# A change to a kernel

A Trainium2 kernel in raw Bass. Each change is traced through the code before it is run; then its result is given, and at the end why.

## The inputs

From the reference program:

~~~python
D_MODEL = 1024
BATCH = 1
SEQ = 512
DEPTH = 2
CHUNK = 64
MEM_LEN = 256
EPS = 1e-6
SC_DIM = 512
SC_WIDTH = 3
SSM_HEADS = 16
SSM_HEAD_DIM = 64
SSM_INNER = SSM_HEADS * SSM_HEAD_DIM
SSM_GROUPS = 2
SSM_STATE = 128
SSM_CONV = 4
SSM_CONV_DIM = SSM_INNER + 2 * SSM_GROUPS * SSM_STATE
GDN_HEADS = 8
GDN_DK = 128
GDN_DV = 128
GDN_CONV = 4
GDN_QK = GDN_HEADS * GDN_DK
GDN_V = GDN_HEADS * GDN_DV
SB_HEADS = 8
SB_HEAD_DIM = 64
SB_DIM = SB_HEADS * SB_HEAD_DIM
SB_BLOCK = 128
XA_HEADS = 4
XA_HEAD_DIM = D_MODEL // XA_HEADS
MOE_GROUPS = 4
MOE_EXPERTS_PER_GROUP = 8
MOE_EXPERTS = MOE_GROUPS * MOE_EXPERTS_PER_GROUP
MOE_TOPK = 2
MOE_FF = 512
MOE_BLOCK = 128
EVEN_SPLITS = (SC_DIM, 2 * SC_DIM, 3 * SC_DIM, 3 * SC_DIM + SSM_INNER, 3 * SC_DIM + SSM_INNER + SSM_CONV_DIM)
EVEN_IN = 3 * SC_DIM + SSM_INNER + SSM_CONV_DIM + SSM_HEADS
EVEN_MIX = SC_DIM + SSM_INNER
GDN_QKV = 2 * GDN_QK + GDN_V
ODD_IN = GDN_QKV + GDN_V + 2 * GDN_HEADS + 3 * SB_DIM
~~~

The reference program's inputs, by name, type and shape:

~~~text
x: float32 [1, 512, 1024]
mem: float32 [1, 256, 1024]
mem_norm: float32 [1024]
final_norm: float32 [1024]
norm_mix: float32 [2, 1024]
norm_xa: float32 [2, 1024]
norm_ffn: float32 [2, 1024]
xa_wq: float32 [2, 1024, 1024]
xa_wk: float32 [2, 1024, 1024]
xa_wv: float32 [2, 1024, 1024]
xa_wo: float32 [2, 1024, 1024]
moe_w_group: float32 [2, 1024, 4]
moe_b_group: float32 [2, 4]
moe_w_expert: float32 [2, 1024, 32]
moe_b_expert: float32 [2, 32]
moe_w_gate: float32 [2, 32, 1024, 512]
moe_w_up: float32 [2, 32, 1024, 512]
moe_w_down: float32 [2, 32, 512, 1024]
ev_w_in: float32 [1, 1024, 4112]
ev_sc_conv: float32 [1, 3, 512]
ev_ssm_conv_w: float32 [1, 4, 1536]
ev_ssm_conv_b: float32 [1, 1536]
ev_ssm_dt_bias: float32 [1, 16]
ev_ssm_a_log: float32 [1, 16]
ev_ssm_d: float32 [1, 16]
ev_ssm_norm: float32 [1, 1024]
ev_w_out: float32 [1, 1536, 1024]
od_w_in: float32 [1, 1024, 5648]
od_gdn_conv: float32 [1, 4, 3072]
od_gdn_dt_bias: float32 [1, 8]
od_gdn_a_log: float32 [1, 8]
od_gdn_norm: float32 [1, 128]
od_w_out: float32 [1, 1536, 1024]
~~~

## The kernel

This version passes the check below. Parts that the changes do not touch are left out, as marked.

~~~python
from contextlib import ExitStack
import numpy as np
import concourse.bass as bass
from concourse import mybir
F32, I32 = mybir.dt.float32, mybir.dt.int32
ALU = mybir.AluOpType
ACT = mybir.ActivationFunctionType
AX = mybir.AxisListType
P = 128
D = 1024
KD = D // P
SEQ = 512
NT = SEQ // P
# ... lines 14 to 17 left out
SSM_H, SSM_P, SSM_G, SSM_N = 16, 64, 2, 128
SSM_INNER = SSM_H * SSM_P
XBC = SSM_INNER + 2 * SSM_G * SSM_N
GH, GDK = 8, 128
# ... lines 22 to 32 left out
def constant_columns():
    r = np.arange(P)
    a, b = r[:, None], r[None, :]
    cols = {
        "ident": a == b,
        "upper": a <= b,
# ... lines 39 to 41 left out
        "ones": np.ones((P, P)),
# ... lines 43 to 55 left out
    at, parts, where = 0, [], {}
# ... lines 57 to 72 left out
def small_columns(i):
# ... lines 74 to 82 left out
    ab0 = 4 * GH * GDK
    cols["w_ab"] = weight_tiles(i["od_w_in"][0][:, ab0:ab0 + 2 * GH])
# ... lines 85 to 96 left out
class Ring:
    def __init__(self, banks, full, free):
        self.banks, self.full, self.free = banks, full, free
        self.filled = self.emptied = 0
    def fill(self):
        n = self.filled
        self.filled += 1
        return self.banks[n % len(self.banks)], n + 1
    def empty(self):
        n = self.emptied
        self.emptied += 1
        return self.banks[n % len(self.banks)], n + 1
    def all(self):
        return self.stored(self.filled)
    def stored(self, n):
        return n + len(self.banks)
# ... lines 113 to 122 left out
        self.slots, self.full, self.free = slots, full, free
# ... lines 124 to 145 left out
        self.arena = sb("arena", 20992)
# ... lines 147 to 150 left out
        self.R = Ring(self.banks[4:], self.sem("dve_bank_full"), self.sem("dve_bank_free"))
# ... lines 152 to 164 left out
    def c(self, name):
        at, n = self.cwhere[name]
        return self.constbuf[:, at:at + n]
    def s(self, name):
        at, n = self.swhere[name]
        return self.smallbuf[:, at:at + n]
    def at(self, off, n, **dims):
        v = self.arena[:, off:off + n]
        if dims:
            names = list(dims)
            v = v.rearrange(f"p ({' '.join(names)} x) -> p {' '.join(names)} x", **dims)
        return v
# ... lines 177 to 180 left out
class Norm:
# ... lines 182 to 235 left out
    def pe(self, pe):
        k = self.k
        for i in range(self.n):
            pe.wait_ge(self.hn, self.hn0 + i + 1)
            for half in range(2):
                bank, free = k.R.fill()
# ... lines 242 to 258 left out
class CrossAttention:
# ... lines 260 to 287 left out
    def pe(self, pe):
        k = self.k
        pe.wait_ge(k.R.free, k.R.all())
        for n in range(2):
# ... lines 292 to 294 left out
            for pair in range(2):
                bank, free = k.A.fill()
# ... lines 297 to 307 left out
        for n in range(2):
# ... lines 309 to 311 left out
            for m in range(4):
                bank, free = k.A.fill()
# ... lines 314 to 321 left out
        for i in range(NT):
            for hp in range(2):
                bank, free = k.A.fill()
# ... lines 325 to 331 left out
        for n in range(2):
# ... lines 333 to 335 left out
            for j in range(NM):
                bank, free = k.A.fill()
# ... lines 338 to 347 left out
        def weighted(hh):
            pe.wait_ge(k.R.free, pt_done[hh])
            pe.wait_ge(k.A.free, v_stored)
            for c in range(2):
                bank, free = k.A.fill()
# ... lines 353 to 358 left out
        for hh in range(XH):
            for j in range(NM):
                bank, free = k.R.fill()
# ... lines 362 to 372 left out
    def act(self, act):
# ... lines 374 to 387 left out
        for i in range(NT):
            for hp in range(2):
                bank, full = k.A.empty()
                act.wait_ge(self.mx, self.mx0 + 2 * i + hp + 1)
                for s in range(2):
                    hh = 2 * hp + s
                    ins = act.activation(self.prob[:, i, hh, :], bank[:, s * MEM:(s + 1) * MEM], ACT.Exp,
# ... lines 395 to 429 left out
    def normalise(self, dve, i):
        k = self.k
        dve.wait_ge(k.A.free, k.A.stored(self.a0 + 12 + 2 * i + 2))
# ... lines 433 to 440 left out
        slot, full, free = k.W.load()
# ... lines 442 to 451 left out
        slot, full, free = own.load()
# ... lines 453 to 459 left out
def project_rows(k, pe, tiles, between=None):
    blocks = [k.W.take() for _ in range(len(tiles) // 4)]
    for _, full, got in blocks:
        pe.wait_ge(full, got)
    for i in range(NT):
        for n in range(2):
            bank, free = k.R.fill()
# ... lines 467 to 505 left out
class Moe:
    DVE_STEPS = 1
    def __init__(self, k, l):
# ... lines 509 to 512 left out
        self.S = k.at(8192, 512, i=NT)
# ... lines 514 to 522 left out
        self.tmp = 14080
# ... lines 524 to 558 left out
    def further(self, eng, body, before=None, after=None):
# ... lines 560 to 615 left out
    def gate_up(self, pe, sg, g, wait, w, alone=False, free_first=False):
# ... lines 617 to 632 left out
    def down(self, pe, sg, g, wait, w, alone=False):
# ... lines 634 to 705 left out
    def pe(self, pe):
        k, sg = self.k, self.main
        self.norm.pe(pe)
        bank, free = k.R.fill()
        pe.wait_ge(k.R.free, free)
        pe.wait_ge(k.R.free, k.R.stored(k.R.filled - 1))
# ... lines 712 to 717 left out
        bank, free = k.R.fill()
        pe.wait_ge(k.R.free, free)
        pe.wait_ge(self.routed, self.routed0 + 1)
        for i in range(NT + 1):
            for j in range(min(i + 1, NT)):
                mm = pe.matmul(bank[:, i * NE:(i + 1) * NE], k.c("supper") if j == i else k.c("ones"),
# ... lines 724 to 763 left out
    def act(self, act):
# ... lines 765 to 768 left out
        act.activation(t["gexp"], t["gdiff"], ACT.Exp).then_inc(self.rexpd, 1)
        act.wait_ge(self.rexp, self.rexp0 + 2)
        act.activation(t["eexp"], t["ediff"], ACT.Exp).then_inc(self.rexpd, 1)
# ... lines 772 to 785 left out
    def route_tiles(self):
        k, at, out = self.k, self.tmp, {}
# ... lines 788 to 831 left out
    def route(self, dve):
        k, t, link = self.k, self.route_tiles(), self.k.dlink
        logits = t["logits"]
        bank, full = k.R.empty()
# ... lines 836 to 839 left out
        dve.wait_ge(k.R.free, k.R.stored(k.R.emptied))
        groups, experts = logits[:, :, 0:NG], logits[:, :, NG:NG + NE]
        link(dve.tensor_reduce(t["gmax"], groups, AX.X, ALU.max))
        dve.tensor_tensor(t["gdiff"], groups, spread(t["gmax"], NG), ALU.subtract).then_inc(self.rexp, 1)
# ... lines 844 to 852 left out
        dve.tensor_tensor(t["ediff"], t["m2"], t["m1"], ALU.subtract).then_inc(self.rexp, 1)
# ... lines 854 to 874 left out
        dve.sem_inc(self.routed, 1)
        bank, full = k.R.empty()
# ... lines 877 to 888 left out
        dve.sem_inc(k.R.free, 1)
# ... lines 890 to 916 left out
        self.further(dve, again, after=lambda: dve.drain().then_inc(self.more_done, 1))
# ... lines 918 to 955 left out
class Even:
# ... lines 957 to 960 left out
    def __init__(self, k):
# ... lines 962 to 983 left out
        (self.dt, self.adt, self.cum, self.ecum, self.tot, self.etot, self.toend, self.dte, self.t0,
         self.t1) = [small(j) for j in range(10)]
        self.ea = k.at(9984, 16)
# ... lines 987 to 1008 left out
    def pool(self, pool):
# ... lines 1010 to 1012 left out
        pool.wait_ge(k.R.free, k.R.stored(self.chunk_r(0)))
        upper = k.c("upper").unsqueeze(1).broadcast_to([P, 4, P])
        for i in range(NT):
# ... lines 1016 to 1018 left out
            def segment(hb):
# ... lines 1020 to 1022 left out
                pool.tensor_tensor(self.G[:, n % 2, :].rearrange("p (h t) -> p h t", h=4), upper,
# ... lines 1024 to 1034 left out
        self.memory.load(pool, k.R.free, k.R.stored(self.r0 + self.R_JOBS - 8 - MemoryRows.R_JOBS))
    def chunk_r(self, i):
        return self.r0 + 8 + 8 + 10 + 2 + 3 * i + 2 * max(i - 1, 0) + 2 * min(i, NT - 1)
    def pe(self, pe):
# ... lines 1039 to 1041 left out
        pe.sem_inc(k.W.free, len(self.PLACES))
        pe.wait_ge(k.R.free, k.R.all())
        def project(ring, w, m):
            bank, free = ring.fill()
# ... lines 1046 to 1060 left out
        def turned(m):
            pe.wait_ge(self.silu, m + 1)
            bank, free = k.R.fill()
# ... lines 1064 to 1068 left out
        bank, free = k.R.fill()
# ... lines 1070 to 1076 left out
        for m in range(12):
# ... lines 1078 to 1080 left out
            if m == 1:
                bank, free = k.R.fill()
# ... lines 1083 to 1085 left out
                pe.matmul(bank[:, 0:64], k.c("upper"), adt, start=True, stop=True)
                pe.matmul(bank[:, 64:128], k.c("ones"), adt, start=True, stop=True).then_inc(k.R.full, 1)
# ... lines 1088 to 1092 left out
        def z_rows(i, n):
            bank, free = k.A.fill()
# ... lines 1095 to 1100 left out
        for i in range(NT):
            tok = slice(i * P, (i + 1) * P)
            bank, free = k.R.fill()
# ... lines 1104 to 1109 left out
            def segment(hb):
                n = 4 * i + hb
                bank, free = k.A.fill()
# ... lines 1113 to 1126 left out
            if i:
                pe.wait_ge(self.state_ready, 2 * i)
                for g in range(SSM_G):
                    bank, free = k.R.fill()
# ... lines 1131 to 1135 left out
            bank, free = k.R.fill()
# ... lines 1137 to 1143 left out
            bank, free = k.R.fill()
# ... lines 1145 to 1148 left out
            if i < NT - 1:
                for g in range(SSM_G):
                    bank, free = k.R.fill()
# ... lines 1152 to 1155 left out
        for i in range(NT):
            pe.wait_ge(self.normed, i + 1)
            for half in range(2):
                bank, free = k.R.fill()
# ... lines 1160 to 1169 left out
    def act(self, act):
        k = self.k
        self.norm.act(act)
        for m in range(4):
            bank, full = k.A.empty()
            act.wait_ge(k.A.full, full)
            if m >= 2:
                act.wait_ge(k.R.free, k.R.stored(self.r0 + 8 + 2 * (m - 2) + 1))
# ... lines 1178 to 1185 left out
        act.activation(self.ea, k.s("a_log"), ACT.Exp).then_inc(self.dte_out, 1)
# ... lines 1187 to 1189 left out
        for m in range(12):
            if m == 3:
                act.wait_ge(self.cexp, 1)
                act.activation(self.ecum, self.cum, ACT.Exp).then_inc(self.dte_out, 1)
                act.activation(self.etot, self.tot, ACT.Exp).then_inc(self.dte_out, 1)
                act.wait_ge(self.cexp, 2)
                act.activation(self.toend, self.t1, ACT.Exp).then_inc(self.dte_out, 1)
# ... lines 1197 to 1210 left out
        def gate(i):
            act.wait_ge(k.A.free, k.A.stored(k.A.emptied))
            act.activation(self.z(i), self.z(i), ACT.Silu).then_inc(self.z_ready, 1)
        for i in range(NT):
# ... lines 1215 to 1217 left out
            for hb in range(4):
                bank, full = k.A.empty()
                act.wait_ge(k.A.full, full)
                act.activation(self.E[:, hb % 2, :], bank, ACT.Exp).then_inc(k.A.free, 1)
# ... lines 1222 to 1235 left out
    def dve(self, dve):
        k = self.k
        link = k.dlink
# ... lines 1239 to 1243 left out
        for m in range(4):
# ... lines 1245 to 1247 left out
            dve.wait_ge(k.A.free, k.A.stored(self.a0 + m + 1))
            dve.tensor_tensor(self.pad3[:, b, 2:2 + SEQ], self.cg[:, b, :], bank, ALU.mult).then_inc(k.R.free, 1)
            dve.wait_ge(k.R.free, k.R.stored(k.R.emptied))
# ... lines 1251 to 1263 left out
        bank, full = k.R.empty()
# ... lines 1265 to 1268 left out
        dve.wait_ge(k.R.free, k.R.stored(k.R.emptied))
        dve.sem_inc(self.dte_in, 1)
        dve.wait_ge(self.dte_out, 4)
        link(dve.scalar_tensor_tensor(self.dt, self.dt, 0.0, self.t0, ALU.max, ALU.add))
        ea = self.ea.unsqueeze(1).broadcast_to([P, NT, SSM_H])
        dve.scalar_tensor_tensor(self.adt, self.dt, -1.0, ea, ALU.mult, ALU.mult).then_inc(self.dt_first, 1)
        for m in range(12):
            dve.wait_ge(k.A.free, k.A.stored(self.a0 + 4 + m + 1))
# ... lines 1277 to 1283 left out
            if m == 1:
                bank, full = k.R.empty()
                dve.wait_ge(k.R.full, full)
                link(dve.tensor_copy(self.cum, bank[:, 0:64].rearrange("p (i h) -> p i h", i=NT)))
                dve.tensor_copy(self.tot, bank[:, 64:128].rearrange("p (i h) -> p i h", i=NT)).then_inc(k.R.free, 1)
                dve.wait_ge(k.R.free, k.R.stored(k.R.emptied))
                link(dve.tensor_tensor(self.t1, self.tot, self.cum, ALU.subtract))
                dve.sem_inc(self.cexp, 2)
# ... lines 1292 to 1296 left out
        upper = k.c("upper").unsqueeze(1).broadcast_to([P, SSM_G, P])
# ... lines 1298 to 1300 left out
        for i in range(NT):
# ... lines 1302 to 1306 left out
            dve.tensor_tensor(self.cb, bank[:, 0:256].rearrange("p (g t) -> p g t", g=2), upper,
                              ALU.mult).then_inc(k.R.free, 1)
            dve.wait_ge(k.R.free, k.R.stored(k.R.emptied))
            def weigh(hb):
                n = 4 * i + hb
                dve.wait_ge(k.A.free, k.A.stored(self.segment_turn(n) + 1))
# ... lines 1313 to 1317 left out
            if i:
# ... lines 1319 to 1324 left out
                dve.wait_ge(k.R.free, k.R.stored(k.R.emptied))
# ... lines 1326 to 1335 left out
            if i < NT - 1:
                for g in range(SSM_G):
                    st = self.state[:, g, :]
                    if i:
                        s3 = st.rearrange("p (h d) -> p h d", h=8)
                        link(dve.tensor_tensor(s3, s3, spread(self.etot[:, i, 8 * g:8 * g + 8], SSM_P), ALU.mult))
# ... lines 1342 to 1347 left out
                dve.wait_ge(k.R.free, k.R.stored(k.R.emptied))
                dve.sem_inc(self.state_ready, 2)
        dve.wait_ge(k.R.free, k.R.stored(k.R.emptied))
# ... lines 1351 to 1367 left out
def softplus_tail(act, x, src, done, base):
    act.activation(x, src, ACT.Abs).then_inc(done, 1)
    act.wait_ge(done, base + 1)
    act.activation(x, x, ACT.Exp, scale=-1.0).then_inc(done, 1)
# ... lines 1372 to 1374 left out
    return m.unsqueeze(1).broadcast_to([P, n, m.shape[1]])
def in_order(setup, level, scan):
    for part in range(4):
        setup(0, part)
    for c in range(NT):
        for l in range(1, LEVELS):
            level(c, l, 0)
            if c and l == 1:
                scan(c - 1, 0)
            level(c, l, 1)
            if c and l < 3:
                scan(c - 1, l)
            if c < NT - 1 and l > 2:
                setup(c + 1, l - 3)
    for part in range(3):
        scan(NT - 1, part)
def half_turns():
    a = [("column", t) for t in range(12)] + [("turned back", t) for t in range(8)]
    r = [("turned", t) for t in range(12)]
    def setup(c, part):
        if part == 0:
            a.extend([("decay", c), ("growth", c)])
        elif part == 1:
            r.extend([("kk", c), ("qk", c)])
        elif part == 2:
            a.extend([("L'", c), ("qk'", c)])
        else:
            a.append(("T0'", c))
    def level(c, l, step):
        for two in range(2):
            if step == 0:
                a.append(("LT", c, l, two))
            else:
                r.extend([("T", c, l, two), ("T'", c, l, two)] if l < LEVELS - 1 else [("T'", c, l, two)])
    def scan(c, part):
        if part == 0 and c:
            r.append(("kS", c))
        elif part == 1:
            a.append(("new", c))
        elif part == 2:
            r.extend([("o", c), ("S", c)] if c < NT - 1 else [("o", c)])
    in_order(setup, level, scan)
    a.extend(("gate", i) for i in range(NT))
    r.extend(("gated", i) for i in range(NT))
    return a, r
class Odd:
    A_TURNS, R_TURNS = half_turns()
    A_HALF, R_HALF = len(A_TURNS), len(R_TURNS)
    W_BLOCKS = 0
    PLACES = (1, 3, 4, 5, 2)
    A_JOBS = 2 * A_HALF + 12 + 8 * 5
    R_JOBS = 8 + 2 + 2 * R_HALF + 32 + 8 + MemoryRows.R_JOBS
    def __init__(self, k):
        self.k = k
        self.uT = k.at(0, 4096, k=KD)
        self.mixT = k.at(4096, 6144, k=MIXT)
        self.norm = Norm(k, lambda i: k.h[:, i, :], NT, k.s("g_mix1"), self.uT)
        self.memory = MemoryRows(k)
        self.qT = k.at(10240, 2048, h=4)
        self.kT = k.at(12288, 2048, h=4)
        self.ktok = k.at(14336, 2048, i=NT)
        self.vtok = k.at(16384, 2048, i=NT)
        self.qtok = k.at(6144, 2048, i=NT)
        self.xpad = k.at(18432, 2 * 516, b=2)
        self.acc = k.at(19464, 1024, b=2)
        self.sil = k.at(8192, 1024, b=2)
        self.sqr = k.at(9216, 1024, b=2)
        self.b = [k.at(8192 + 512 * j, 512, h=4) for j in range(4)] + [k.at(18432 + 512 * j, 512, h=4) for j in range(4)]
# ... lines 1443 to 1451 stand in the diff
        s = lambda n: k.sem(f"gdn_{n}")
        self.pads, self.conv, self.silu = s("pads"), s("convolved"), s("silu")
        self.gin, self.gout, self.gready, self.cin = s("gates_in"), s("gates_out"), s("decays_ready"), s("cum_in")
        self.squares, self.ssum, self.means, self.roots, self.recip, self.scaled = (
            s("squares"), s("square_sums"), s("means"), s("roots"), s("reciprocals"), s("scaled"))
        self.seg, self.edec, self.dmask, self.tinit, self.lmask, self.kd, self.rhs, self.done = (
            s("segments_in"), s("decayed_qk"), s("decay_masked"), s("inverse_begun"), s("level_masked"), s("k_decayed"),
            s("rhs_ready"), s("chunk_done"))
        self.gatedz = s("gated")
        t = lambda n: k.sem(f"stick_{n}")
        self.sa, self.se, self.ssp, self.sw, self.swm = (
            t("sizes"), t("softplus"), t("softplus_masked"), t("weights"), t("weights_masked"))
    def loads(self):
        w = self.k.dram["od_w_in"][0]
        cols = []
        for hf in range(2):
            cols += [512 * hf, 1024 + 512 * hf, 2048 + 512 * hf, 3072 + 512 * hf]
        base = 4 * GH * GDK + 2 * GH
        cols += [base, base + 512, base + 1024]
        for c in cols:
            yield w[:, c:c + 512].rearrange("(k p) n -> p k n", p=P)
        for j in range(3):
            yield self.k.dram["od_w_out"][0][j * 512:(j + 1) * 512, :].rearrange("(k p) n -> p k n", p=P)
    def sp(self, sp):
        load_own_ring(self.k, sp, "odd", self.w0, self.PLACES, self.loads(),
                      (self.k.A.free, self.k.A.stored(self.a0 + self.A_JOBS)))
    def A(self, hf, *key):
        return self.a0 + hf * self.A_HALF + self.A_TURNS.index(key)
    def R(self, hf, *key):
        return self.r0 + 10 + hf * self.R_HALF + self.R_TURNS.index(key)
    def stored_a(self, hf, *key):
        return self.k.A.stored(self.A(hf, *key) + 1)
    def stored_r(self, hf, *key):
        return self.k.R.stored(self.R(hf, *key) + 1)
    def buffers(self, c):
        if c % 2 == 0:
            return self.b
        slot = self.k.W6.slots[self.w0 % WSLOTS].rearrange("p (j h t) -> p j h t", j=8, h=4)
        return [slot[:, j, :, :] for j in range(8)]
    def stick_buffers(self):
        k = self.k
        slot = k.W6.slots[self.w0 % WSLOTS]
        return [k.at(16384, 1280), slot[:, 0:1280]], [k.at(17664, 1280), k.at(18944, 1280), slot[:, 1280:2560]]
    def pe(self, pe):
        k = self.k
        self.norm.pe(pe)
        k.W = own_ring(k, "odd", self.w0, self.PLACES)
        pe.sem_inc(k.W.free, len(self.PLACES))
        pe.wait_ge(k.R.free, k.R.all())
        bank, free = k.R.fill()
        pe.wait_ge(k.R.free, free)
        wab = k.s("w_ab").rearrange("p (k n) -> p k n", k=KD)
        for i in range(NT):
            for c in range(KD):
# ... lines 1506 to 1517 stand in the diff
            self.pe_gate(pe, hf)
        self.pe_stick(pe)
        project_rows(k, pe, [self.mixT[:, c, :] for c in range(MIXT)], self.memory.norm.pe)
        pe.drain().then_inc(k.W.free, k.W.owed)
        k.W = k.W6
    def block(self, pe):
        w, full, got = self.k.W.take()
        pe.wait_ge(full, got)
        return w.rearrange("p (k n) -> p k n", k=KD)
    def columns(self, pe, w, m):
        k = self.k
        bank, free = k.A.fill()
        pe.wait_ge(k.A.free, free)
        for c in range(KD):
            mm = pe.matmul(bank, w[:, c, m * P:(m + 1) * P], self.uT[:, c, :], start=c == 0, stop=c == KD - 1)
            k.W.first(mm)
        mm.then_inc(k.A.full, 1)
    def rows(self, pe, w, i):
        k = self.k
        bank, free = k.A.fill()
        pe.wait_ge(k.A.free, free)
        for c in range(KD):
            mm = pe.matmul(bank, self.uT[:, c, i * P:(i + 1) * P], w[:, c, :], start=c == 0, stop=c == KD - 1)
            k.W.first(mm)
        mm.then_inc(k.A.full, 1)
    def four(self, pe, ring, f, turn=None, heads=range(4)):
        assert turn is None or turn == ring.filled
        bank, free = ring.fill()
        pe.wait_ge(ring.free, free)
        for h in heads:
            mm = f(bank[:, h * P:(h + 1) * P], h)
        mm.then_inc(ring.full, 1)
    def pe_project(self, pe, hf):
        k = self.k
        def turned(t):
            pe.wait_ge(self.silu, 12 * hf + t + 1)
            self.four(pe, k.R, lambda out, i: pe.transpose(out, self.sil[:, t % 2, i * P:(i + 1) * P], k.c("ident")))
        for t in range(12):
# ... lines 1556 to 1561 stand in the diff
                turned(t - 2)
        turned(10)
        turned(11)
        for kind, x in enumerate((self.qtok, self.ktok)):
            pe.wait_ge(self.scaled, 8 * hf + 4 * kind + 4)
            for h in range(4):
                self.four(pe, k.A, lambda out, i: pe.transpose(out, x[:, i, h * P:(h + 1) * P], k.c("ident")))
    def pe_setup(self, pe, hf, c, part):
        k, n, b = self.k, 4 * hf + c, self.buffers(c)
        tok = slice(c * P, (c + 1) * P)
        if part == 0:
            for key, lhs, rhs in (("decay", "upper", b[1]), ("growth", "ones", b[0])):
                assert k.A.filled == self.A(hf, key, c)
                bank, free = k.A.fill()
                pe.wait_ge(k.A.free, free)
                pe.wait_ge(self.seg, 2 * n + 2)
                pe.matmul(bank, k.c(lhs), rhs.rearrange("p h t -> p (h t)"), start=True, stop=True).then_inc(k.A.full, 1)
        elif part == 1:
            if c == 0:
                pe.wait_ge(k.A.free, self.stored_a(hf, "turned back", 7))
            self.four(pe, k.R, lambda out, h: pe.matmul(out, self.kT[:, h, tok], self.kT[:, h, tok], start=True,
                                                        stop=True), self.R(hf, "kk", c))
            self.four(pe, k.R, lambda out, h: pe.matmul(out, self.qT[:, h, tok], self.kT[:, h, tok], start=True,
                                                        stop=True), self.R(hf, "qk", c))
        elif part == 2:
            pe.wait_ge(k.R.free, self.stored_r(hf, "qk", c))
            self.four(pe, k.A, lambda out, h: pe.transpose(out, b[0][:, h, :], k.c("ident")), self.A(hf, "L'", c))
            self.four(pe, k.A, lambda out, h: pe.transpose(out, b[2][:, h, :], k.c("ident")), self.A(hf, "qk'", c))
        else:
            pe.wait_ge(self.tinit, n + 1)
            self.four(pe, k.A, lambda out, h: pe.transpose(out, b[6][:, h, :], k.c("ident")), self.A(hf, "T0'", c))
    def pe_level(self, pe, hf, c, l, step):
        k, n, b = self.k, 4 * hf + c, self.buffers(c)
        product = lambda x, y: lambda out, h: pe.matmul(out, x[:, h, :], y[:, h, :], start=True, stop=True)
        for two in range(2):
            heads = range(2 * two, 2 * two + 2)
            if step == 0:
                pe.wait_ge(self.lmask, 6 * n + l)
                if l > 1:
                    pe.wait_ge(k.R.free, self.stored_r(hf, "T", c, l - 1, two))
                self.four(pe, k.A, product(b[2], b[6]), self.A(hf, "LT", c, l, two), heads)
                continue
            if l > 1:
                pe.wait_ge(k.R.free, self.stored_r(hf, "T'", c, l - 1, two))
            pe.wait_ge(k.A.free, self.stored_a(hf, "LT", c, l, two))
            if l < LEVELS - 1:
                self.four(pe, k.R, product(b[7], b[0]), self.R(hf, "T", c, l, two), heads)
            self.four(pe, k.R, product(b[0], b[7]), self.R(hf, "T'", c, l, two), heads)
    def pe_scan(self, pe, hf, c, part):
        k, n, b, state = self.k, 4 * hf + c, self.buffers(c), self.state
        if part == 0:
            if c:
                pe.wait_ge(self.edec, 2 * n + 2)
                pe.wait_ge(self.done, n)
                self.four(pe, k.R, lambda out, h: pe.matmul(out, b[5][:, h, :], state[:, h, :], start=True, stop=True),
                          self.R(hf, "kS", c))
        elif part == 1:
            pe.wait_ge(k.R.free, self.stored_r(hf, "T'", c, LEVELS - 1, 1))
            pe.wait_ge(self.rhs, n + 1)
            self.four(pe, k.A, lambda out, h: pe.matmul(out, b[7][:, h, :], b[6][:, h, :], start=True, stop=True),
                      self.A(hf, "new", c))
        else:
            pe.wait_ge(k.A.free, self.stored_a(hf, "new", c))
            def out_rows(out, h):
                if c:
                    pe.matmul(out, b[4][:, h, :], state[:, h, :], start=True, stop=False)
                return pe.matmul(out, b[3][:, h, :], b[0][:, h, :], start=c == 0, stop=True)
            self.four(pe, k.R, out_rows, self.R(hf, "o", c))
# ... lines 1630 to 1633 left out
    def pe_gate(self, pe, hf):
# ... lines 1635 to 1639 left out
        for i in range(NT):
            pe.wait_ge(self.gatedz, 4 * hf + i + 1)
            bank, free = k.R.fill()
            pe.wait_ge(k.R.free, free)
            for j in range(4):
                mm = pe.transpose(bank[:, j * P:(j + 1) * P], self.vtok[:, i, j * P:(j + 1) * P], k.c("ident"))
                k.W.first(mm)
            mm.then_inc(k.R.full, 1)
    def width(self, kt):
        return SEQ - kt * P
    def span(self, x, kt):
        at = sum(self.width(j) for j in range(kt))
        return x[:, at:at + self.width(kt)]
    def pe_stick(self, pe):
        k = self.k
        pe.wait_ge(k.R.free, k.R.all())
        for _ in range(2):
            w = self.block(pe)
            for m in range(4):
                self.columns(pe, w, m)
            k.W.owed += 1
        w = self.block(pe)
        for i in range(NT):
            self.rows(pe, w, i)
        k.W.owed += 1
        pe.wait_ge(k.A.free, k.A.all())
        sps, lgs = self.stick_buffers()
        def logits(hh):
            m, at = hh // 2, SBD * (hh % 2)
            for kt in reversed(range(NT)):
                bank, free = k.A.fill()
                pe.wait_ge(k.A.free, free)
                pe.matmul(bank[:, 0:self.width(kt)], self.sk[at:at + SBD, m, kt * P:(kt + 1) * P],
                          self.sq[at:at + SBD, m, kt * P:SEQ], start=True, stop=True).then_inc(k.A.full, 1)
        def between(hh):
            for j, kt in enumerate(reversed(range(NT))):
                pe.wait_ge(self.ssp, 4 * hh + j + 1)
                bank, free = k.R.fill()
                pe.wait_ge(k.R.free, free)
                for later in range(kt, NT):
                    mm = pe.matmul(bank[:, (later - kt) * P:self.width(kt)],
                                   k.c("lower") if later == kt else k.c("ones"), self.span(sps[hh % 2], later),
                                   start=later == kt, stop=later == NT - 1)
                mm.then_inc(k.R.full, 1)
        def values(hh):
            pe.wait_ge(self.swm, 4 * hh + 4)
            at = SBD * (hh % 2)
            bank, free = k.A.fill()
            pe.wait_ge(k.A.free, free)
            for kt in range(NT):
                mm = pe.matmul(bank[at:at + SBD, kt * P:SEQ], self.sv[:, kt, hh * SBD:(hh + 1) * SBD],
                               self.span(lgs[hh % 3], kt), start=kt == 0, stop=kt == NT - 1)
            mm.then_inc(k.A.full, 1)
        logits(0)
        for hh in range(SBH):
            if hh < SBH - 1:
                logits(hh + 1)
            between(hh)
            if hh:
                values(hh - 1)
        values(SBH - 1)
        pe.wait_ge(k.A.free, k.A.all())
        pe.wait_ge(k.R.free, k.R.all())
    def act(self, act):
        k = self.k
        self.norm.act(act)
        act.activation(self.ea, k.s("gdn_alog"), ACT.Exp).then_inc(self.gout, 1)
# ... lines 1707 to 1715 stand in the diff
                       for f in (self.act_setup, self.act_level, self.act_scan)))
            self.act_gate(act, hf)
        self.act_stick(act)
        self.memory.norm.act(act)
    def act_project(self, act, hf):
        k = self.k
        w = k.s("gdn_conv")
        act.wait_ge(self.pads, hf + 1)
        def silu(t):
            n = 12 * hf + t
            act.wait_ge(self.conv, n + 1)
            if t >= 2:
# ... lines 1728 to 1733 stand in the diff
            bank, full = k.A.empty()
            act.wait_ge(k.A.full, full)
            if t >= 2:
                act.wait_ge(self.silu, 12 * hf + t - 1)
            tile = 8 * (t // 4) + 4 * hf + t % 4
            act.activation(self.xpad[:, t % 2, 3:3 + SEQ], bank, ACT.Copy)
            act.activation(self.acc[:, t % 2, :], bank, ACT.Copy,
                           scale=w[:, 4 * tile + 3:4 * tile + 4]).then_inc(k.A.free, 1)
            if t:
                silu(t - 1)
        silu(11)
        for x in (self.qT, self.kT):
            for h in range(4):
                bank, full = k.A.empty()
                act.wait_ge(k.A.full, full)
                act.activation(x[:, h, :], bank, ACT.Copy).then_inc(k.A.free, 1)
    def act_store(self, act, dst, func=ACT.Copy):
        k = self.k
        bank, full = k.A.empty()
        act.wait_ge(k.A.full, full)
        act.activation(dst, bank.rearrange("p (h t) -> p h t", h=4), func).then_inc(k.A.free, 1)
    def act_setup(self, act, hf, c, part):
        n, b = 4 * hf + c, self.buffers(c)
        if part == 0:
            if hf or c > 1:
                act.wait_ge(self.done, max(n - 1, 4 * hf))
            self.act_store(act, b[2], ACT.Exp)
            self.act_store(act, b[3], ACT.Exp)
        elif part == 2:
            self.act_store(act, b[1])
            act.wait_ge(self.edec, 2 * n + 2)
            self.act_store(act, b[3])
        elif part == 3:
            self.act_store(act, b[7])
    def act_level(self, act, hf, c, l, step):
        if step == 0:
            for two in range(2):
                bank, full = self.k.A.empty()
                act.wait_ge(self.k.A.full, full)
                heads = slice(2 * two, 2 * two + 2)
                act.activation(self.buffers(c)[0][:, heads, :], bank.rearrange("p (h t) -> p h t", h=4)[:, heads, :],
                               ACT.Copy).then_inc(self.k.A.free, 1)
    def act_scan(self, act, hf, c, part):
        if part == 1:
            self.act_store(act, self.buffers(c)[0])
    def act_gate(self, act, hf):
        k = self.k
        act.wait_ge(self.done, 4 * hf + 4)
        for i in range(NT):
            bank, full = k.A.empty()
            act.wait_ge(k.A.full, full)
            if i >= 2:
                act.wait_ge(self.gatedz, 4 * hf + i - 1)
            act.activation(self.b[4 + i % 2], bank.rearrange("p (h t) -> p h t", h=4), ACT.Silu).then_inc(k.A.free, 1)
            if i == 1:
                act.wait_ge(self.means, 2 * hf + 2)
                act.activation(k.stat[:, 16:32], k.stat[:, 16:32], ACT.Sqrt).then_inc(self.roots, 1)
    def act_stick(self, act):
        k = self.k
        for x, scale in ((self.sq, SBD ** -0.5), (self.sk, 1.0)):
            for m in range(4):
                bank, full = k.A.empty()
                act.wait_ge(k.A.full, full)
                act.activation(x[:, m, :], bank, ACT.Copy, scale=scale).then_inc(k.A.free, 1)
        for i in range(NT):
            bank, full = k.A.empty()
            act.wait_ge(k.A.full, full)
            act.activation(self.sv[:, i, :], bank, ACT.Copy).then_inc(k.A.free, 1)
        def store_values(hh):
            at = SBD * (hh % 2)
            bank, full = k.A.empty()
            act.wait_ge(k.A.full, full)
            act.activation(self.mixT[at:at + SBD, 8 + hh // 2, :], bank[at:at + SBD, :], ACT.Copy).then_inc(k.A.free, 1)
        r0 = self.r0 + 10 + 2 * self.R_HALF
        sps, lgs = self.stick_buffers()
        def softplus(hh):
            for kt in reversed(range(NT)):
                bank, full = k.A.empty()
                act.wait_ge(k.A.full, full)
                act.activation(self.span(lgs[hh % 3], kt), bank[:, 0:self.width(kt)], ACT.Copy).then_inc(k.A.free, 1)
            for j, kt in enumerate(reversed(range(NT))):
                act.wait_ge(self.sa, 4 * hh + j + 1)
                sp = self.span(sps[hh % 2], kt)
                act.activation(sp, sp, ACT.Exp, scale=-1.0).then_inc(self.se, 1)
            for j, kt in enumerate(reversed(range(NT))):
                act.wait_ge(self.se, 8 * hh + j + 1)
                sp = self.span(sps[hh % 2], kt)
                act.activation(sp, sp, ACT.Ln, bias=1.0).then_inc(self.se, 1)
        softplus(0)
        for hh in range(SBH):
            if hh < SBH - 1:
                softplus(hh + 1)
            for j, kt in enumerate(reversed(range(NT))):
                act.wait_ge(k.R.free, k.R.stored(r0 + 4 * hh + j + 1))
                lt = self.span(lgs[hh % 3], kt)
                act.activation(lt, lt, ACT.Exp).then_inc(self.sw, 1)
            if hh:
                store_values(hh - 1)
        store_values(SBH - 1)
    def dve(self, dve):
        k, link = self.k, self.k.dlink
        self.norm.dve(dve)
        bank, full = k.R.empty()
        dve.wait_ge(k.R.full, full)
        raw = bank[:, 0:64].rearrange("p (i n) -> p i n", i=NT)
        bias = k.s("gdn_dtb").unsqueeze(1).broadcast_to([P, NT, GH])
        link(dve.tensor_tensor(self.araw, raw[:, :, 0:GH], bias, ALU.add))
        dve.tensor_copy(self.braw, raw[:, :, GH:2 * GH]).then_inc(k.R.free, 1)
        dve.wait_ge(k.R.free, k.R.stored(k.R.emptied))
        dve.sem_inc(self.gin, 1)
        dve.wait_ge(self.gout, 5)
        link(dve.scalar_tensor_tensor(self.t0, self.araw, 0.0, self.t0, ALU.max, ALU.add))
        ea = self.ea.unsqueeze(1).broadcast_to([P, NT, GH])
# ... lines 1847 to 1860 stand in the diff
                       for f in (self.dve_setup, self.dve_level, self.dve_scan)))
            self.dve_gate(dve, hf)
        self.dve_stick(dve)
        add_rows(k, dve, self.memory.norm.dve)
    def dve_project(self, dve, hf):
        k, link = self.k, self.k.dlink
        w = k.s("gdn_conv")
        dve.memset(self.xpad[:, :, 0:3], 0.0).then_inc(self.pads, 1)
        dve.wait_ge(self.pads, hf + 1)
        def store(t):
            bank, full = k.R.empty()
            dve.wait_ge(k.R.full, full)
            dst = (self.qtok, self.ktok, self.vtok)[t // 4]
            dve.tensor_copy(dst[:, :, (t % 4) * P:(t % 4 + 1) * P],
                            bank.rearrange("p (i f) -> p i f", i=NT)).then_inc(k.R.free, 1)
        for t in range(12):
            dve.wait_ge(k.A.free, self.stored_a(hf, "column", t))
            tile = 8 * (t // 4) + 4 * hf + t % 4
            for j in range(3):
                ins = dve.scalar_tensor_tensor(self.acc[:, t % 2, :], self.xpad[:, t % 2, j:j + SEQ],
                                               w[:, 4 * tile + j:4 * tile + j + 1], self.acc[:, t % 2, :], ALU.mult,
                                               ALU.add)
                if j < 2:
# ... lines 1884 to 1889 stand in the diff
                self.reduce_square(dve, 12 * hf + n, k.stat[:, 16 + 4 * n:20 + 4 * n])
            if t == 10:
                dve.wait_ge(self.ssum, 12 * hf + 8)
                dve.tensor_scalar(k.stat[:, 16:48], k.stat[:, 16:48], EPS, None, ALU.add).then_inc(self.means, 1)
                dve.wait_ge(self.roots, 2 * hf + 1)
                link(dve.reciprocal(k.stat[:, 16:48], k.stat[:, 16:48]))
                dve.tensor_scalar(k.stat[:, 16:32], k.stat[:, 16:32], GDK ** -0.5, None,
                                  ALU.mult).then_inc(self.recip, 1)
        store(10)
        store(11)
    def reduce_square(self, dve, n, dst):
        dve.wait_ge(self.squares, n + 1)
        dve.tensor_reduce(dst, self.sqr[:, n % 2, :].rearrange("p (h d) -> p h d", h=4), AX.X,
                          ALU.add).then_inc(self.ssum, 1)
    def dve_setup(self, dve, hf, c, part):
        k, n, b, link = self.k, 4 * hf + c, self.buffers(c), self.k.dlink
        tok = slice(c * P, (c + 1) * P)
        if part == 1:
            dve.wait_ge(k.A.free, self.stored_a(hf, "growth", c))
            dve.tensor_tensor(b[4], self.qT[:, :, tok], b[3], ALU.mult).then_inc(self.edec, 1)
            dve.tensor_tensor(b[5], self.kT[:, :, tok], b[3], ALU.mult).then_inc(self.edec, 1)
            bank, full = k.R.empty()
            dve.wait_ge(k.R.full, full)
            dve.wait_ge(self.dmask, 2 * n + 2)
            dve.scalar_tensor_tensor(b[0].rearrange("p h t -> p (h t)"), bank, -1.0,
                                     b[0].rearrange("p h t -> p (h t)"), ALU.mult, ALU.mult).then_inc(k.R.free, 1)
            bank, full = k.R.empty()
            dve.wait_ge(k.R.full, full)
            dve.tensor_tensor(b[2], bank.rearrange("p (h t) -> p h t", h=4), b[2], ALU.mult).then_inc(k.R.free, 1)
        elif part == 2:
            dve.wait_ge(k.R.free, self.stored_r(hf, "kk", c))
            link(dve.tensor_tensor(b[6], b[0], over_heads(k.c("below0")), ALU.mult))
            dve.tensor_tensor(b[6], b[6], over_heads(k.c("ident")), ALU.add).then_inc(self.tinit, 1)
    def dve_level(self, dve, hf, c, l, step):
        k, b = self.k, self.buffers(c)
        if step == 1:
            for two in range(2):
                heads = slice(2 * two, 2 * two + 2)
                for t in (b[6], b[7]) if l < LEVELS - 1 else (b[7],):
                    bank, full = k.R.empty()
                    dve.wait_ge(k.R.full, full)
                    dve.tensor_tensor(t[:, heads, :], t[:, heads, :],
                                      bank.rearrange("p (h t) -> p h t", h=4)[:, heads, :],
                                      ALU.add).then_inc(k.R.free, 1)
    def dve_scan(self, dve, hf, c, part):
        k, n, b, link, state = self.k, 4 * hf + c, self.buffers(c), self.k.dlink, self.state
        four = lambda bank: bank.rearrange("p (h t) -> p h t", h=4)
        heads = slice(4 * hf, 4 * hf + 4)
        if part == 0:
            v = self.vtok[:, c, :].rearrange("p (h d) -> p h d", h=4)
            dve.wait_ge(k.A.full, self.A(hf, "LT", c, LEVELS - 1, 1) + 1)
            if c:
                bank, full = k.R.empty()
                dve.wait_ge(k.R.full, full)
                dve.tensor_tensor(b[6], v, four(bank), ALU.subtract).then_inc(k.R.free, 1)
                dve.wait_ge(k.R.free, self.stored_r(hf, "kS", c))
                v = b[6]
            dve.tensor_tensor(b[6], v, spread(self.beta[:, c, heads], P), ALU.mult).then_inc(self.rhs, 1)
        elif part == 2:
            bank, full = k.R.empty()
            dve.wait_ge(k.R.full, full)
            dve.tensor_copy(self.vtok[:, c, :], bank).then_inc(k.R.free, 1)
            if c < NT - 1:
                if c:
                    link(dve.tensor_tensor(state, state, spread(self.etot[:, c, heads], P), ALU.mult))
                bank, full = k.R.empty()
                dve.wait_ge(k.R.full, full)
# ... lines 1957 to 1960 left out
            dve.wait_ge(k.R.free, k.R.stored(k.R.emptied))
            dve.sem_inc(self.done, 1)
    def dve_gate(self, dve, hf):
        k, link = self.k, self.k.dlink
# ... lines 1965 to 1976 left out
    def dve_stick(self, dve):
        k, link = self.k, self.k.dlink
# ... lines 1979 to 1981 left out
        def sizes(hh):
            for j, kt in enumerate(reversed(range(NT))):
                dve.wait_ge(k.A.free, k.A.stored(a0 + 4 * hh + max(hh - 2, 0) + j + 1))
# ... lines 1985 to 1994 left out
        for hh in range(SBH):
            if hh < SBH - 1:
                sizes(hh + 1)
            for kt in reversed(range(NT)):
# ... lines 1999 to 2001 left out
                dve.tensor_tensor(lt, lt, bank[:, 0:self.width(kt)], ALU.subtract).then_inc(k.R.free, 1)
# ... lines 2003 to 2008 left out
    def pool(self, pool):
        k = self.k
        for hf in range(2):
# ... lines 2012 to 2023 left out
            pool.wait_ge(self.gready, 1)
# ... lines 2025 to 2035 left out
        self.memory.load(pool, k.A.free, k.A.stored(self.a0 + self.A_JOBS))
# ... lines 2037 to 2040 left out
    def pool_setup(self, pool, hf, c, part):
        k, n, b = self.k, 4 * hf + c, self.buffers(c)
        heads = slice(4 * hf, 4 * hf + 4)
        if part == 0:
# ... lines 2045 to 2050 left out
            pool.tensor_tensor(b[0], over_heads(k.c("upper")), g, ALU.mult).then_inc(self.seg, 1)
# ... lines 2052 to 2066 left out
    def pool_scan(self, pool, hf, c, part):
        n, b = 4 * hf + c, self.buffers(c)
        if part == 0 and c < NT - 1:
            pool.wait_ge(self.lmask, 6 * n + 6)
            kt = self.ktok[:, c, :].rearrange("p (h d) -> p h d", h=4)
            pool.tensor_tensor(b[1], kt, spread(self.egl[:, c, slice(4 * hf, 4 * hf + 4)], P),
# ... lines 2073 to 2089 left out
def build_program(nc, dram, consts, small, which=STAGES):
    with ExitStack() as ctx:
# ... lines 2092 to 2103 left out
        dchain, achain, pchain = k.sem("dve_chain"), k.sem("act_chain"), k.sem("pool_chain")
# ... lines 2105 to 2124 left out
        def _(pe):
            pe.sem_inc(k.W.free, WSLOTS)
# ... lines 2127 to 2134 left out
        def _(act):
            k.alink = Links(act, achain)
            act.sem_inc(k.A.free, len(k.A.banks))
            act.wait_ge(ready, 48)
            for n, st in enumerate(plan):
                if n:
                    between(act, n)
                assert k.A.emptied == st.a0, (n, k.A.emptied, st.a0)
                st.act(act)
                if isinstance(st, (Even, Odd, CrossAttention)) and isinstance(plan[n + 1], (CrossAttention, Moe)):
                    end = st.r0 + st.R_JOBS
                    memory = 0 if isinstance(st, CrossAttention) else MemoryRows.R_JOBS
                    plan[n + 1].norm.early(act, lambda i: k.R.stored(end - 6 + 2 * i - (memory if i < 2 else 0)))
        @block.vector
        def _(dve):
            k.dlink = Links(dve, dchain)
            dve.sem_inc(k.R.free, len(k.R.banks))
            for name in ("pair", "more0", "more1"):
                if f"{name}_sc_added" in k.sems:
                    dve.sem_inc(k.sem(f"{name}_sc_added"), 2)
            dve.wait_ge(ready, 48)
            for n, st in enumerate(plan):
                if n:
                    between(dve, n)
                assert k.R.emptied == st.r0, (n, k.R.emptied, st.r0)
# ... lines 2160 to 2177 left out
~~~

## The check

Each version is built for the chip and then run in the instruction-level simulator with its race detector on. The run must end, and the outputs must be finite and agree with the reference within bounds. A version can fail by a data race, a semaphore race, a deadlock, NaN or inf, wrong values, a read of memory that it has not written, or a refusal by the build. The simulator fills memory that was never written with NaN and refuses most reads of bytes that still belong to an earlier tile.

## Change 1, to the kernel above

~~~diff
--- before.py
+++ after.py
@@ -1443,9 +1443,9 @@
         self.state = k.at(20480, 512, h=4)
         per = lambda j: k.decays[:, 32 * j:32 * j + 32].rearrange("p (i h) -> p i h", i=NT)
         self.g, self.beta, self.egl, self.etot = per(0), per(1), per(2), per(3)
-        tmp = lambda j: k.at(8192 + 32 * j, 32, i=NT)
+        tmp = lambda j: k.at(20496 + 32 * j, 32, i=NT)
         self.araw, self.braw, self.t0, self.cum, self.ebeta, self.den = [tmp(j) for j in range(6)]
-        self.ea = k.at(8192 + 32 * 6, GH)
+        self.ea = k.at(20496 + 32 * 6, GH)
         self.sq = k.at(10240, 2048, m=4)
         self.sk = k.at(12288, 2048, m=4)
         self.sv = k.at(14336, 2048, i=NT)
@@ -1506,12 +1506,6 @@
                 mm = pe.matmul(bank[:, i * 16:(i + 1) * 16], self.uT[:, c, i * P:(i + 1) * P], wab[:, c, :],
                                start=c == 0, stop=c == KD - 1)
         mm.then_inc(k.R.full, 1)
-        bank, free = k.R.fill()
-        pe.wait_ge(k.R.free, free)
-        pe.wait_ge(self.cin, 1)
-        g = self.g.rearrange("p i h -> p (i h)")
-        pe.matmul(bank[:, 0:32], k.c("upper"), g, start=True, stop=True)
-        pe.matmul(bank[:, 32:64], k.c("ones"), g, start=True, stop=True).then_inc(k.R.full, 1)
         for hf in range(2):
             self.pe_project(pe, hf)
             in_order(*(lambda c, *part, f=f: f(pe, hf, c, *part) for f in (self.pe_setup, self.pe_level, self.pe_scan)))
@@ -1556,6 +1550,13 @@
             if t % 4 == 0:
                 w = self.block(pe)
             self.columns(pe, w, t % 4)
+            if (hf, t) == (0, 1):
+                bank, free = k.R.fill()
+                pe.wait_ge(k.R.free, free)
+                pe.wait_ge(self.cin, 1)
+                g = self.g.rearrange("p i h -> p (i h)")
+                pe.matmul(bank[:, 0:32], k.c("upper"), g, start=True, stop=True)
+                pe.matmul(bank[:, 32:64], k.c("ones"), g, start=True, stop=True).then_inc(k.R.full, 1)
             if t % 4 == 3:
                 k.W.owed += 1
             if t >= 2:
@@ -1707,9 +1708,6 @@
         act.wait_ge(self.gin, 1)
         softplus_tail(act, self.t0, self.araw, self.gout, 1)
         act.activation(self.ebeta, self.braw, ACT.Exp, scale=-1.0).then_inc(self.gout, 1)
-        act.wait_ge(self.gin, 2)
-        act.activation(self.egl, self.egl, ACT.Exp).then_inc(self.gout, 1)
-        act.activation(self.etot, self.etot, ACT.Exp).then_inc(self.gout, 1)
         for hf in range(2):
             self.act_project(act, hf)
             in_order(*(lambda c, *part, f=f: f(act, hf, c, *part)
@@ -1728,6 +1726,10 @@
                 act.wait_ge(k.R.full, self.R(hf, "turned", t - 2) + 1)
             act.activation(self.sil[:, t % 2, :], self.acc[:, t % 2, :], ACT.Silu).then_inc(self.silu, 1)
         for t in range(12):
+            if (hf, t) == (0, 3):
+                act.wait_ge(self.gin, 2)
+                act.activation(self.egl, self.egl, ACT.Exp).then_inc(self.gout, 1)
+                act.activation(self.etot, self.etot, ACT.Exp).then_inc(self.gout, 1)
             if t == 11:
                 act.wait_ge(self.means, 2 * hf + 1)
                 act.activation(k.stat[:, 16:48], k.stat[:, 16:48], ACT.Sqrt).then_inc(self.roots, 1)
@@ -1847,14 +1849,6 @@
         dve.scalar_tensor_tensor(self.g, self.t0, -1.0, ea, ALU.mult, ALU.mult).then_inc(self.cin, 1)
         link(dve.tensor_scalar(self.den, self.ebeta, 1.0, None, ALU.add))
         link(dve.reciprocal(self.beta, self.den))
-        bank, full = k.R.empty()
-        dve.wait_ge(k.R.full, full)
-        link(dve.tensor_copy(self.cum, bank[:, 0:32].rearrange("p (i h) -> p i h", i=NT)))
-        dve.tensor_copy(self.etot, bank[:, 32:64].rearrange("p (i h) -> p i h", i=NT)).then_inc(k.R.free, 1)
-        dve.wait_ge(k.R.free, k.R.stored(k.R.emptied))
-        dve.tensor_tensor(self.egl, self.etot, self.cum, ALU.subtract).then_inc(self.gin, 1)
-        dve.wait_ge(self.gout, 7)
-        dve.sem_inc(self.gready, 1)
         for hf in range(2):
             self.dve_project(dve, hf)
             in_order(*(lambda c, *part, f=f: f(dve, hf, c, *part)
@@ -1884,6 +1878,16 @@
                     link(ins)
                 else:
                     ins.then_inc(self.conv, 1)
+            if (hf, t) == (0, 1):
+                bank, full = k.R.empty()
+                dve.wait_ge(k.R.full, full)
+                link(dve.tensor_copy(self.cum, bank[:, 0:32].rearrange("p (i h) -> p i h", i=NT)))
+                dve.tensor_copy(self.etot, bank[:, 32:64].rearrange("p (i h) -> p i h", i=NT)).then_inc(k.R.free, 1)
+                dve.wait_ge(k.R.free, k.R.stored(k.R.emptied))
+                dve.tensor_tensor(self.egl, self.etot, self.cum, ALU.subtract).then_inc(self.gin, 1)
+            if (hf, t) == (0, 4):
+                dve.wait_ge(self.gout, 7)
+                dve.sem_inc(self.gready, 1)
             if t >= 2:
                 store(t - 2)
             for n in {6: (0, 1), 7: (2, 3), 10: (4, 5, 6, 7)}.get(t, ()):
~~~

### Trace

1. The diff, hunk by hunk.
- Constructor: the six gate temporaries move from 8192 + 32j to 20496 + 32j, and `ea` moves from 8384 to 20688.
- `pe`: the second R fill (`upper`/`ones` times `g`, waiting on `cin`) is removed ahead of the half loop.
- `pe_project`: the same block appears after `columns` at (hf, t) = (0, 1).
- `act`: the wait `gin` 2 and the two Exp of `egl` and `etot` are removed.
- `act_project`: they return at the top of trip (0, 3).
- `dve`: the drain of the sums bank, the `egl` subtract, the wait `gout` 7 and the `gready` increment are removed.
- `dve_project`: drain and subtract return at (0, 1) after the convolution; the `gout` wait and `gready` return at (0, 4).

2. Does the new placement fit, and what shares it? The temporaries occupy 20496..20688 and `ea` occupies 20688..20696; the arena ends at 20992. `xpad` is 18432..19464. `acc` is 19464..20488, so it ends 8 columns below `araw`. `state` is 20480..20992 and covers them all. `b[4..7]` end at 20480. `sil` (8192..9216) and `sqr` (9216..10240) no longer meet the temporaries. That matters because `cum` is now written during projection, when `silu(0)` has already been let loose on `sil`. The only overlap within this stage is with `state`.

3. Can `state` be written while a temporary is live? Its first write is in the c = 0 scan on VectorE, after `dve_project(0)` has returned. The reads of `araw` and `braw` by ScalarE end with `gout` 5, on which VectorE waits. `t0` and `ea` are read by VectorE to make `g`; the write of `g` increments `cin`, on which PE waits before the sums that VectorE later waits for. `ebeta` and `den` are read under `link`. `cum` is last read by the `egl` subtract, whose `gin` increment lets ScalarE through to `gout` 7, awaited by VectorE at t = 4. Every temporary is therefore dead before the scan. The `state` reads in PE are guarded by `if c:` and `done`, so no temporary is mistaken for state. The second half does not recompute the temporaries, so they do not disturb the old state.

4. Could an earlier stage still use 20496..20696 when ScalarE writes `ea`? The write follows `self.norm.act(act)`. The body of `Norm`, most of `Moe`'s buffers and `between` are left out, so that cross-stage overlap cannot be worked out. No printed line puts another live tile there.

5. R ring order. PE fills turn r0+8 for the raw gates (the norm takes 8 turns). At t = 0 it calls only `columns`, on A. At t = 1 it calls `columns`, then fills r0+9. `turned(0)` comes at t = 2, taking r0+10, which equals `R(0, "turned", 0)`. VectorE empties r0+8 in `dve`, r0+9 at t = 1 and r0+10 in `store(0)` at t = 2. Both sides agree, and the hf = 1 trips add nothing. The total stays at 10 before the turned tiles, as `R_JOBS` counts. The four R banks start with `free` = 4; fill n waits for n + 1, so r0+9 has its own bank, distinct from that of r0+8 and that of r0+10. No bank conflict is added.

6. Do the first trips deadlock? PE needs `cin` 1 at t = 1. VectorE increments it after `gout` 5, and ScalarE supplies five: `ea`, three from `softplus_tail` (base 1, its waits inside), and `ebeta`. All precede `act_project`. VectorE needs the raw bank, which PE filled before t = 0. This closes without needing any column.
- ScalarE, t = 0: copies column 0. t = 1: copies column 1, then `silu(0)` waits `conv` 1, from VectorE trip 0.
- VectorE, trip 1: waits for column 1 stored, convolves (`conv` 2), then waits R.full r0+10. PE supplies it right after the column 1 matmuls, with no further dependence on ScalarE.
- ScalarE, t = 2: waits `silu` 1 before rewriting slot 0, then `silu(1)` waits `conv` 2, already signalled ahead of the drain.
- PE, t = 2: `turned(0)` waits `silu` 1. VectorE `store(0)` takes it at t = 2.
- ScalarE, t = 3: waits `gin` 2. The second increment is VectorE's subtract in trip 1, which waits on nothing ScalarE does at t = 3.
- VectorE, trip 4: waits column 4 stored; ScalarE issues both Exp at t = 3, before column 4. `gout` 7 is met.
The chain is acyclic.

7. Could Pool stall on the later `gready`? Lines 2012 to 2023 ahead of its wait are left out. If they hold the squares, they run before it. If the squares came after it, the earliest reader is `reduce_square` at t = 6, while `gready` rises at t = 4. ScalarE's `silu(t)` for t of 2 or more shows only the waits on `conv`, which VectorE gives, and on R.full for the turned tile, so it needs no Pool progress before VectorE trip 4. Neither order blocks.

8. Data orders among the moved instructions. `cum` is copied under `link`; `etot` is copied with an R.free increment and followed by the wait for `stored(k.R.emptied)`, so the subtract reads landed bytes. This wait is needed because the Trainium skill's VectorE page says the pipeline drain does not make a same-engine read-after-write safe. The subtract signals `gin` on completion, so ScalarE's in-place Exp of `etot` cannot run ahead of the subtract's read of it. `g`, `beta`, `egl` and `etot` sit in `k.decays`, apart from `xpad`, `acc` and `stat[:, 16:48]`.

9. Do neighbours suffer? VectorE's block at (0, 1) sits after `conv` has been signalled and before the next `link`; its `link` calls use the chain in program order. For t = 2, ScalarE may overwrite `acc[0]` and `xpad[0]` while the block runs, but the block touches neither. PE's two added matmuls write columns 0:32 and 32:64 of one bank, each `start=True, stop=True`. Neither accumulates afterwards. By the PSUM page of the Trainium skill, the second start clears written bits but not data, so the first result stays.

10. Semaphore meaning. `gin` gets one `sem_inc` and then the subtract's increment; the second needs `gout` 5, hence `gin` 1 consumed. `gout` 6 and 7 need `gin` 2, after VectorE has passed its wait on 5. `cin` is incremented once. `gready` follows `gout` 7, so Pool sees final `egl` and `etot`; `beta` was linked much earlier. No wait can be met by a different increment.

11. Later readers. `edec`, `rhs` and the state scaling all come in `in_order` after `dve_project(0)`, past `gout` 7. PE reads Pool's products of `g` through `seg`. W accounting: the block is between `columns` and `owed += 1`, and touches no `owed` because t = 1 is not 3 mod 4.

12. Weighing. The turns match, the dependency chain is acyclic, and the operands are legal. The riskiest new access is the temporaries laid over `state`, closed by `dve.wait_ge(self.gout, 7)` at t = 4 ahead of the first state write. What remains uncertain is a tenant from an earlier stage at 20496, in unprinted lines. The forecast is a run that ends with matching values.

Verdict before the run: it passes the check (chance of passing: 88 in 100).

### Result

The version passed the check.

## Why change 1 passed

A near version failed with a data race:

~~~text
RaceCondition: Single-core race (core 0)
WRITE(arena) without proper synchronization with prior op WRITE(arena) which is Activation instruction #239, but this WRITE is only synchronized with Activation instructions through #238.
Prior Instruction I-6971 : ACT Activation wait:S[gdn_convolved]>=1 out=[dt.float32@arena_set+8192:[[20992, 128], [1, 512]]] in=[dt.float32@arena_set+19464:[[20992, 128], [1, 512]], 0, 1, 0] func=ActivationFunctionType.Silu  update:S[gdn_silu]++1
Current Instruction I-8916 : DVE TensorCopy wait:S[dve_bank_full]>=116 out=[dt.float32@arena_set+8288:[[20992, 128], [1, 32]]] in=[dt.float32@bank7_set:[[512, 128], [1, 32]]]  update:S[dve_chain]++1
~~~

From that version to this one:

~~~diff
--- before.py
+++ after.py
@@ -1444,7 +1444,7 @@
         per = lambda j: k.decays[:, 32 * j:32 * j + 32].rearrange("p (i h) -> p i h", i=NT)
         self.g, self.beta, self.egl, self.etot = per(0), per(1), per(2), per(3)
-        tmp = lambda j: k.at(8192 + 32 * j, 32, i=NT)
+        tmp = lambda j: k.at(20496 + 32 * j, 32, i=NT)
         self.araw, self.braw, self.t0, self.cum, self.ebeta, self.den = [tmp(j) for j in range(6)]
-        self.ea = k.at(8192 + 32 * 6, GH)
+        self.ea = k.at(20496 + 32 * 6, GH)
         self.sq = k.at(10240, 2048, m=4)
         self.sk = k.at(12288, 2048, m=4)
~~~

Moving the sums drain to VectorE trip (0, 1) puts the write of `self.cum` after the first convolution has been signalled. In the original kernel the drain stood before `dve_project`, so `cum` at 8288 was written and consumed before `conv` reached 1, and `silu(0)` could not yet write `sil`.

In the moved position nothing orders the two. ScalarE's `silu(0)` needs only `gdn_convolved` >= 1, given in VectorE trip 0. VectorE's `cum` copy in trip 1 waits only for the R bank. The near version shows this: I-6971 writes `sil[:, 0, :]`, 8192 to 8704, and I-8916 writes `cum`, 32 columns from 8288 (8192 + 32*3), inside that range. VectorE was synchronized only through Activation instruction #238, and the Silu is #239.

The differing line, `tmp = lambda j: k.at(20496 + 32 * j, 32, i=NT)`, puts `cum` at 20592 to 20624. That is clear of `sil` and `sqr` (8192 to 10240) and of `acc`, which ends at 20488. The new place lies inside `state` (20480 to 20992), but `state` is first written in the scan of chunk 0, after `dve_project(0)`. By then VectorE has passed `dve.wait_ge(self.gout, 7)`, which follows the last use of `cum`. The rule is the message's: overlapping writes by two engines need synchronization.

On a chip. No chip run of this version is shown, and a pass in the simulator leaves that open.

The trace in hindsight. The forecast was right. Step 2 decided it: it saw that `sil` "no longer meet the temporaries" and that `cum` is now written after `silu(0)` may run. Step 3 closed the new overlap with `state`. Step 12 ranks `state` as the riskiest access, while the near run shows that the overlap with `sil` is the one that breaks.

Step 4 left open an earlier tenant near 20496, and step 7 left open Pool's lines before `gready`; both rested on left-out lines. The pass shows no race or deadlock there in the simulator. Step 5's ring count agrees with the message: `dve_bank_full` >= 116 is turn 115, and 115 mod 4 = 3 gives `bank7`, the last of four.

To carry over. When a block that writes scratch is moved later into a loop, check the scratch columns against every buffer that other engines may already be writing at the new position, and then check any new address against the first write of whatever shares it.
